# A change to a kernel

A Trainium2 kernel in raw Bass. Each change is traced through the code before it is run; then its result is given, and at the end why.

## The inputs

From the reference program:

~~~python
D_MODEL = 1024
BATCH = 1
SEQ = 512
DEPTH = 1
MEM_LEN = 256
FOX_HEADS = 8
FOX_HEAD_DIM = 64
DSA_HEADS = 8
DSA_HEAD_DIM = 64
IDX_HEADS = 8
IDX_DIM = 64
MEM_HEADS = 4
MEM_HEAD_DIM = 128
BRANCH_WIDTH = 512
N_BRANCHES = 3
D_FF = 2816
ROPE_THETA = 10000.0
Q_BLOCK = 128
TOPK_MAX = 256
EPS = 1e-6
SPLIT_SIZES = (
    BRANCH_WIDTH, BRANCH_WIDTH, BRANCH_WIDTH,
    FOX_HEADS,
    BRANCH_WIDTH, DSA_HEAD_DIM, DSA_HEAD_DIM,
    IDX_HEADS * IDX_DIM, IDX_DIM, IDX_HEADS,
    BRANCH_WIDTH,
    N_BRANCHES * D_MODEL,
)
SPLIT_POINTS = tuple(int(v) for v in np.cumsum(SPLIT_SIZES)[:-1])
D_IN = int(sum(SPLIT_SIZES))
D_MIX = D_MODEL
C_CONV = D_MIX // 2
C_POOL = D_MIX - C_CONV
CONV_HEADS = 8
CONV_WIDTH = 31
POOL_WINDOWS = (2, 4, 8, 16)
N_POOL_GROUPS = len(POOL_WINDOWS)
POOL_GROUP = C_POOL // N_POOL_GROUPS
D_IN_2 = 2 * C_CONV + C_POOL
D_FF_2 = ((8 * D_MODEL // 3 + 255) // 256) * 256
RMS_EPS = 1e-6
LN_EPS = 1e-5
_drawn_inputs = setup_inputs
def setup_inputs(seed=0):
    out = dict(first_inputs(seed))
    for name, value in second_inputs(seed + 1).items():
        if name != "x":
            out[name + "_2"] = value
    return out
def setup_inputs(seed=0):
    import zlib
    import numpy as np
    out = dict(_drawn_inputs(seed))
    spreads = {}
    factors = {'ffn1_norm': 4.72,
     'mix_norm': 4.511,
     'mem_norm': 8.0,
     'fox_q_norm': 8.0,
     'fox_k_norm': 8.0,
     'dsa_q_norm': 8.0,
     'dsa_k_norm': 8.0,
     'mem_q_norm': 8.0,
     'mem_k_norm': 8.0,
     'ffn2_norm': 6.614,
     'b_in_2': 38.186,
     'b_dw_2': 20.163,
     'ln_g_2': 84.683,
     'ln_b_2': 200.0,
     'g_mix_2': 8.0,
     's_pool_2': 8.0,
     'g_ffn_2': 8.0}
    for name, (base, spread) in spreads.items():
        noise = np.random.default_rng([zlib.crc32(name.encode()), seed]).standard_normal(out[name].shape)
        drawn = base * np.exp(spread * noise) if base else spread * noise
        out[name] = __import__('jax').numpy.asarray(drawn.astype(out[name].dtype))
    for name, factor in factors.items():
        out[name] = (out[name] * factor).astype(out[name].dtype)
    return out
~~~

## The kernel

This version passes the check below. Parts that the changes do not touch are left out, as marked.

~~~python
from contextlib import ExitStack
import numpy as np
import concourse.bass as bass
from concourse import mybir
ALU = mybir.AluOpType
ACT = mybir.ActivationFunctionType
F32 = mybir.dt.float32
F32R = mybir.dt.float32r
I32 = mybir.dt.int32
P = 128
D = 1024
S = 512
MEM = 256
DK = D // P
BW = 512
BK = BW // P
HEADS = 8
HD = 64
# ... lines 19 to 23 left out
TAPS = 31
# ... lines 25 to 28 left out
MASKED = -1.0e30
TAKEN = -3.0e38
TURN_RAD = float(2 * np.pi)
TURN_PARTS = (6.28125, 0.0019378662109375, -2.562999725341797e-06, 3.968374517882012e-09)
ROUNDER = 1.5 * 2.0 ** 23
# ... lines 34 to 39 stand in the diff
N_GU, N_DN, N_IN, N_BR, N_WO, N_IN2, N_WO2 = 2 * FC, FC, len(IN_STEPS) + GATES, 12, 8, 12, 8
U_GU1 = 0
U_DN1 = U_GU1 + N_GU
U_IN = U_DN1 + N_DN
U_BR = U_IN + N_IN
# ... lines 45 to 64 left out
NV = sum(n for _, n in VEC_COLS.values())
# ... lines 66 to 71 left out
ITEMS = ([("idx", h, q, (q + 1) * P) for q in range(1, QB) for h in range(HEADS)]
# ... lines 73 to 95 left out
def build(nc, T):
    ctx = ExitStack()
    with ctx:
# ... lines 99 to 106 left out
        raw = at("raw_weights", [P, RING, DK * P], F32)
        wl = at("weights_low", [P, RING, DK * P], F32R, raw_at)
        wh = at("weights_high", [P, RING, DK * P], F32R)
        h = at("residual", [P, DK, S], F32)
        x_at = base[0]
        xh = at("input_high", [P, DK, S], F32R)
        xl = at("input_low", [P, DK, S], F32R)
# ... lines 114 to 148 left out
        vec = at("vectors", [P, NV], F32)
        ident = at("identity", [P, P], F32)
        ones = at("ones", [P, P], F32)
        bd = at("ones_by_head", [P, P], F32)
        cmask = at("causal_mask", [P, S], F32)
# ... lines 154 to 158 left out
        km = at("mem_k", [P, 4, MEM], F32)
# ... lines 160 to 169 left out
        tiles = [at(f"tile{i}", [P, S], F32) for i in range(9)]
        ident_r = at("identity_rounded", [P, P], F32R)
        mask_r = at("causal_mask_rounded", [P, P], F32R, big + 28 * K2 + 1536)
        assert base[0] <= 229368, base[0]
        def v(name, c=0):
            o = VEC_COLS[name][0] + c
            return vec[:, o:o + 1]
# ... lines 177 to 194 left out
        bank = [ctx.enter_context(nc.psum_tensor(f"bank{i}", [P, S], F32)) for i in range(8)]
        sems = {}
        def sem(name):
            if name not in sems:
                sems[name] = ctx.enter_context(nc.semaphore(name))
            return sems[name]
        raw_loaded = [sem(f"raw_loaded{i}") for i in range(RING)]
        high_done, low_done, unit_done = sem("high_done"), sem("low_done"), sem("unit_done")
        t_in, sq_in, halves = [tiles[i] for i in (0, 1, 2, 5)], tiles[3:5], tiles[6:8]
        soft, probs_t, cum = [*tiles[2:5], tiles[8]], tiles[5:7], tiles[8]
        fbias = [tiles[0], tiles[1], cos, sin]
        score_banks = bank[2:5]
        proj = [bank[0], bank[1], bank[7]]
        pooled = tiles[4:8]
        ln_sq = [tiles[0][:, :], tiles[1][:, :], tiles[2][:, :], tiles[3][:, :]]
        tap_sums, conv_bank, maps = {0: bank[2], 1: bank[4]}, bank[6], [bank[5], bank[4]]
        NORM = ("fq", "fk", "dk", "dq", "mq", "km")
        ROPE = ("iq", "ik", "dq", "dk")
        TURN = ("fv", "vm", "ik", "dk")
        INPUTS = ("ffn1", "mix", "ffn2", "mix2", "ffn3", "final")
        NORMS = ("ffn1", "mix", "mem", "ffn2", "mix2", "ln", "ffn3", "final")
        def fed(name, m):
            return INPUTS.index(name) * DK + m + 1
# ... lines 218 to 224 stand in the diff
            return sum(k in kinds for k in steps[:j + 1])
        def chunk_of(steps, j):
            return steps[:j].count(steps[j])
        def tokens(kind):
            return MEM if kind in ("km", "vm") else S
        def heads(kind):
            return 1 if kind in ("mq", "km") else 2
# ... lines 232 to 240 left out
        def chunk_parts(c):
            return (och[:, c - 8, :], ocl[:, c - 8, :]) if c >= 8 else (xh[:, c, :], xl[:, c, :])
# ... lines 243 to 249 left out
        POOL_SQUARES = 5
        MEM_STEP = 0
        SEARCH0 = HEADS // 2
        def gate_unit(g):
            return U_IN + len(IN_STEPS) + g
        def gates_at(n):
            return [g for g in range(GATES) if GATE_STEP[g] + 1 == n]
        def stacked_part(c, b, s):
            return stacked[s * BLOCK:(s + 1) * BLOCK, STACK * (c - 1) + b, TAPS - s:TAPS - s + S]
        def glu_part(c, b):
            return glu[b * BLOCK:(b + 1) * BLOCK, c, TAPS - 1:]
# ... lines 261 to 277 stand in the diff
                    for s in range(RING):
                        sp.wait_ge(unit_done, i * RING + (s - RING + 1))
                        sp.dma_start(raw[:, s, :], T["weights"][bass.ds(i * RING + s, 1)].rearrange("a p n -> p (a n)")
                                     ).then_inc(raw_loaded[s], 16)
            weights(1, U_IN2 // RING)
            for u in range(U_IN2 // RING * RING, U_WO2 // RING * RING + 2 * RING):
                sp.wait_ge(unit_done, u - RING + 1)
                sp.dma_start(raw[:, u % RING, :], T["weights"][u]).then_inc(raw_loaded[u % RING], 16)
                for c in STACKED:
                    if u == U_IN2 + 2 * c + 6:
                        sp.wait_ge(sem("glu_done"), c + 1)
                        for b in range(STACK // 2):
                            for s in range(STACK):
                                sp.dma_start(stacked_part(c, b, s), glu_part(c, b)).then_inc(sem(f"stacked_low{c}"), 16)
            weights(U_WO2 // RING + 2, UNITS // RING)
            for m in range(DK):
                sp.wait_ge(sem("out_ready"), m + 1)
                sp.dma_start(T["out_t"][:, m, :], out_t[:, m, :]).then_inc(sem("out_stored"), 16)
            sp.wait_ge(sem("out_stored"), 16 * DK)
# ... lines 297 to 302 stand in the diff
            def low_parts(first, end):
                start, stop = -(-first // RING), end // RING
                for u in range(first, start * RING):
                    low_part(u)
                with pool.Fori(start, stop) as i:
                    for s in range(RING):
                        low_part(s, i)
                for u in range(stop * RING, end):
                    low_part(u)
            added_up = [0]
            def add_square(total, square):
                pool.tensor_tensor(total, total, square, ALU.add).then_inc(sem("squares_added"), 1)
                added_up[0] += 1
                pool.wait_ge(sem("squares_added"), added_up[0])
            def add_squares(name):
# ... lines 318 to 327 stand in the diff
                m = j - MEM_STEP - 4
                if 1 <= m < DK:
                    pool.wait_ge(sem("mem_square"), m + 1)
                    add_square(mem_in[:, 0, :], mem_in[:, m, :])
                i = j - 2
                if IN_STEPS[i] in NORM:
                    k, n = upto_step(IN_STEPS, NORM, i), tokens(IN_STEPS[i])
                    pool.wait_ge(sem("in_square_high"), k)
                    pool.tensor_tensor(sq_low[k % 2][:, 0:n], sq_in[k % 2][:, 0:n], sq_high[k % 2][:, 0:n].bitcast(F32),
                                       ALU.subtract).then_inc(sem("in_square_low"), 1)
            for g in range(GATES):
                low_part(gate_unit(g) + 2)
                pool.wait_ge(sem("gates_out"), g + 1)
                pool.tensor_tensor(gate_slot(g), gate_slot(g), rstd[:, :], ALU.mult).then_inc(sem("gates_scaled"), 1)
            low_parts(U_BR + 2, U_GU2 + 2)
            add_squares("ffn2")
            low_parts(U_GU2 + 2, U_IN2 + 2)
            add_squares("mix2")
            low_parts(U_IN2 + 2, U_GU3 + 2)
            add_squares("ffn3")
            low_parts(U_GU3 + 2, UNITS)
            add_squares("final")
        @block.tensor
        def _(pe):
            def products(out, u, k, rh, rl, start, stop):
                w = slice(k * P, (k + 1) * P)
# ... lines 354 to 364 stand in the diff
                    if first and m == held[0]:
                        pe.wait_ge(sem(held[1]), held[2])
                    mm = products(bank[m][:, :], u, m, rh, rl, bool(first), False)
                mm.then_inc(unit_done, 1)
            def spread_last(name, u, first, second):
                pe.wait_ge(low_done, u + 2)
                for m in range(DK):
                    mm = products(bank[m][:, :], u, m, *first, False, False)
                    if m == DK - 1:
                        mm.then_inc(unit_done, 1)
                    mm = products(bank[m][:, :], u + 1, m, *second, False, True)
                    mm.then_inc(sem(f"{name}_gathered") if m < DK - 1 else unit_done, 1)
            def pair_start(name, u0, out0, out1):
                for k in range(DK + 3):
# ... lines 379 to 386 stand in the diff
                                pe.wait_ge(sem("residual_added"), added(name, 1))
# ... lines 388 to 398 stand in the diff
                mm.then_inc(sem("norm_sum"), 1)
            def spread_factor(name):
                pe.wait_ge(sem("norm_inverse"), nth(name))
                for b in range(QB):
                    mm = pe.matmul(bank[5][:, b * P:(b + 1) * P], root[:, 1, b:b + 1].to_broadcast([P, P]),
                                   ident[:, :], start=True, stop=True)
# ... lines 405 to 413 stand in the diff
                        for g in range(2):
                            project(u0 + 2 * c + g, bank[2 * c + g][:, :], xh, xl, i * 4 + (u0 + 2 * c + g + 1))
            def down(name, feed, u0):
                pe.wait_ge(sem(f"{feed}_factor"), 1)
                pe.wait_ge(sem(f"{name}_split"), 3)
                for f in range(2):
                    spread_unit(u0 + f, hh[:, f, :], hl[:, f, :], u0 + f + 1, first=(4, 5, 6, 7, 0, 1, 2, 3) if f == 0 else (), held=(0, f"{name}_banks", FC))
                pe.wait_ge(sem(f"{name}_split"), FC)
                with pe.Fori(0, (FC - 6) // 4) as i:
                    for c in range(4):
                        f = bass.ds(i * 4 + (c + 2), 1)
                        spread_unit(u0 + 2 + c, hh[:, f, :].rearrange("p a n -> p (a n)"),
                                    hl[:, f, :].rearrange("p a n -> p (a n)"), i * 4 + (u0 + c + 3))
                pe.wait_ge(sem(f"{name}_split"), FC + 1)
                for f in range(FC - 4, FC - 2):
                    spread_unit(u0 + f, hh[:, f, :], hl[:, f, :], u0 + f + 1)
                spread_last(name, u0 + FC - 2, (hh[:, FC - 2, :], hl[:, FC - 2, :]), (hh[:, FC - 1, :], hl[:, FC - 1, :]))
            def stepped(fill):
                n_steps = len(IN_STEPS)
                for j in range(2, n_steps + FLUSH):
                    if j == 2:
                        pair_start("mix", U_IN, proj[0][:, :], proj[1][:, :])
                    if j < n_steps:
# ... lines 437 to 443 left out
                        rh, rl = (mem_h, mem_l) if n == MEM else (xh, xl)
# ... lines 445 to 481 left out
                    if j == MEM_STEP + 11:
                        pe.wait_ge(sem("squares_added"), squares("mix") + DK - 1)
                        for b in range(MEM // P):
                            mm = pe.matmul(bank[6][:, b:b + 1], mem_in[:, 0, b * P:(b + 1) * P], ones[:, 0:1],
                                           start=True, stop=True)
                        mm.then_inc(sem("norm_sum"), 1)
                    if j == MEM_STEP + 12:
                        pe.wait_ge(sem("norm_inverse"), nth("mem"))
                        for b in range(MEM // P):
# ... lines 491 to 496 stand in the diff
                for g in range(GATES):
                    u = gate_unit(g)
                    if g == 0:
                        pe.wait_ge(sem("in_taken"), len(IN_STEPS))
                    for k in range(DK):
                        for part in range(3):
                            if k == 0 and part == 0:
                                pe.wait_ge(low_done, u + 1)
                                if g >= 2:
                                    pe.wait_ge(sem("gates_out"), g - 1)
                            w = slice(k * P, (k + 1) * P)
                            mm = pe.matmul(bank[g % 2][:, :], (wl if part == 1 else wh)[:, u % RING, w],
                                           (xl if part == 2 else xh)[:, k, :],
                                           start=(k == 0 and part == 0), stop=(k == DK - 1 and part == 2))
                            if k == DK - 1 and part == 2:
                                mm.then_inc(unit_done, 1)
                            elif g == GATES - 1 and part == 2:
# ... lines 514 to 530 left out
            def scores(p):
                kind, _, _, ext = ITEMS[2 * p]
# ... lines 533 to 539 left out
                for part in range(parts):
                    for n in (2 * p, 2 * p + 1):
                        left, right = score_operands(n)
                        cols = slice(part * size, part * size + size)
# ... lines 544 to 591 left out
            def branch(m, n):
# ... lines 593 to 596 left out
                for k in range(BK):
                    b = (m * 3 + n) * BK + k
                    if b % DK == 0:
                        pe.wait_ge(low_done, U_BR + b // DK + 1)
                    if m == 0:
                        pe.wait_ge(sem("out_split"), n * BK + k + 1)
                    rh, rl, o = ((xh, xl, 0), (xh, xl, 4), (och, ocl, 0))[n]
                    mm = products(bank[3 * (m % 2) + n][:, :], U_BR + b // DK, b % DK,
                                  rh[:, o + k, :], rl[:, o + k, :], k == 0, k == BK - 1)
                    if b % DK == DK - 1:
                        mm.then_inc(unit_done, 1)
# ... lines 608 to 672 left out
            def pool_half(first, end):
                for b in range(first, end):
                    u, (k, m) = U_WO2 + b // DK, POOL_HALF[b]
                    if b % DK == 0:
                        pe.wait_ge(low_done, u + 1)
# ... lines 678 to 684 left out
                    if b % DK == DK - 1:
                        mm.then_inc(unit_done, 1)
# ... lines 687 to 721 left out
            gate_up("g3", "ffn3", U_GU3)
            down("g3", "ffn3", U_DN3)
            pe.wait_ge(sem("residual_added"), added("final", 4))
            sums("final")
            pe.wait_ge(sem("residual_added"), added("final", 5))
            spread_factor("final")
        @block.scalar
        def _(act):
            def high(u, i=None):
                wait, trip = (lambda c: c) if i is None else (lambda c: i * 4 + c), u // RING + 1
                act.wait_ge(raw_loaded[u % RING], 16 * trip if i is None else i * 16 + 16 * trip)
                if u >= RING or i is not None:
                    act.wait_ge(unit_done, wait(u - RING + 1))
                act.copy(wh[:, u % RING, :], raw[:, u % RING, :]).then_inc(high_done, 1)
# ... lines 736 to 745 stand in the diff
                               ).then_inc(sem("norm_root"), 1)
            def feed(name, gain, u_last):
                after(u_last)
                for m in range(DK):
                    act.wait_ge(sem("residual_added"), added(name, m))
                    feed_chunk(name, gain, m)
            def take_gates(n, cast=True):
                for g in gates_at(n):
                    if cast:
                        after(gate_unit(g))
                    act.wait_ge(unit_done, gate_unit(g) + 1)
                    act.copy(gate_slot(g), bank[g % 2][:, :]).then_inc(sem("gates_out"), 1)
            def stepped():
                n_steps = len(IN_STEPS)
                for j in range(n_steps + FLUSH):
                    take_gates(j - n_steps - FLUSH)
                    if j < n_steps:
                        after(U_IN + j)
# ... lines 764 to 775 left out
                    if 0 <= i < n_steps and IN_STEPS[i] in NORM:
# ... lines 777 to 779 left out
                        act.activation(norm_banks[k % 2][:, 0:n], norm_banks[k % 2][:, 0:n], ACT.Sqrt, bias=eps[:, 0:1],
                                       scale=float(heads(kind)) / P).then_inc(sem("in_rooted"), 1)
                    if j == 2:
# ... lines 783 to 785 left out
                        act.activation(forget[:, 1], forget[:, 1], ACT.Exp, scale=-1.0).then_inc(sem("act_own"), 1)
# ... lines 787 to 801 left out
                    if 0 <= i < n_steps and IN_STEPS[i] in ROPE:
# ... lines 803 to 809 left out
                        for to in range(0, HD if kind in ("dk", "ik") else P, half):
                            of = to + (half if to % HD == 0 else -half)
                            mm = act.copy(halves[k % 2][to:to + half, :], t_in[i % 4][of:of + half, :])
                        mm.then_inc(sem("in_rotated"), 1)
                    if j == 7:
                        act.wait_ge(sem("forget_out"), 1)
                        act.dma_start(T["forget_sums"], cum[0:HEADS, :]).then_inc(sem("forget_stored"), 16)
                    for t, step in ((ki, 0), (kd, IN_STEPS.index("dk"))):
                        if j == step + 4:
                            act.wait_ge(sem("in_roped"), upto_step(IN_STEPS, ROPE, step))
                            act.dma_start(t[HD:P, :], t[0:HD, :]).then_inc(sem("shared_keys"), 16)
# ... lines 821 to 834 stand in the diff
                        act.copy(hh[:, f, :].rearrange("p a n -> p (a n)"), tiles[2 + c][:, :]
                                 ).then_inc(sem(f"{name}_high"), 1)
                pair(None)
                with act.Fori(1, FC // 2) as i:
                    pair(i)
            def rotary_tables():
# ... lines 841 to 844 left out
                act.activation(cos[:, :], turns[:, :], ACT.Sin, bias=eps[:, 2:3], scale=-1.0
                               ).then_inc(sem("sine"), 1)
            def down(u0, loads=(), between=None):
                for f in range(2):
                    after(u0 + f)
                if between:
                    between()
                with act.Fori(0, (FC - 6) // 4) as i:
                    for c in range(4):
                        after(u0 + 2 + c, i)
                for f in range(FC - 4, FC - 2):
                    after(u0 + f)
# ... lines 857 to 871 stand in the diff
            feed("mix", "mix_norm", U_IN - 1)
            stepped()
            def bias(hd):
                act.dma_start(fbias[hd % 4][:, :], T["forget_sums"][hd, :].partition_broadcast(P)
# ... lines 876 to 882 left out
            def take_turned(p):
                for n in (2 * (p - TURN_LAG), 2 * (p - TURN_LAG) + 1):
# ... lines 885 to 888 left out
                    act.copy(probs_t[s % 2][:, 0:ext], bank[5 + s % 2][:, 0:ext]).then_inc(sem("turned_out"), 1)
            for p in range(LAST):
# ... lines 891 to 910 left out
                if ends_chunk(p - WEIGH_LAG):
                    c = chunk_id(2 * (p - WEIGH_LAG))
                    act.wait_ge(sem("weighed"), 2 * (p - WEIGH_LAG - IDX_PAIRS) + 2)
                    act.copy(chunk_home(c), heads_bank[:, :]).then_inc(sem("heads_out"), 1)
# ... lines 915 to 922 left out
                for c in SPLITS.get(p, ()):
# ... lines 924 to 926 left out
                    elif c == DK - 1:
                        act.wait_ge(unit_done, U_BR)
                    else:
                        act.wait_ge(sem("out_split"), 8)
                    act.copy(chunk_parts(c)[0], chunk_home(c)).then_inc(sem("out_high"), 1)
# ... lines 932 to 943 left out
            for u in range(U_BR, U_BR + N_BR):
                if u >= U_BR + 2:
                    after(u)
                for m in range(DK):
                    if U_BR + (12 * m + 11) // DK == u:
                        act.wait_ge(sem("merge_summed"), m + 1)
                        act.copy(mgh[:, m, :], tiles[3 + m % 2][:, :]).then_inc(sem("merged_high"), 1)
# ... lines 951 to 972 left out
            def map_high(i):
                g = WINDOW_OF[i]
                act.wait_ge(sem("pool_out"), i + 1)
                act.copy(wo2_high[:, 4 + g, :], ymix_pool[:, g, :]).then_inc(sem("mixed_high"), 1)
# ... lines 977 to 1002 left out
            for c in range(4):
                act.wait_ge(sem("centred"), c + 1)
                act.activation(ln_sq[c], conv[:, c, :], ACT.Square).then_inc(sem("ln_square"), 1)
# ... lines 1006 to 1010 left out
            for c in range(4):
# ... lines 1012 to 1014 left out
                act.copy(wo2_high[:, c, :], ymix[:, c, :]).then_inc(sem("mixed_high"), 1)
# ... lines 1016 to 1025 left out
        def _(dve):
# ... lines 1027 to 1031 left out
            def low(name, gain, m):
                dve.wait_ge(sem("input_high"), fed(name, m))
                dve.scalar_tensor_tensor(out=xl[:, m, :], in0=h[:, m, :], scalar=v(gain, m),
                                         in1=xh[:, m, :].bitcast(F32), op0=ALU.mult, op1=ALU.subtract
                                         ).then_inc(sem("input_low"), 1)
# ... lines 1037 to 1039 left out
            def total_squares(name):
                for i, m in enumerate((*range(POOL_SQUARES + 1, DK), 0)):
                    if m:
                        dve.wait_ge(sem("input_square"), fed(name, m))
                    else:
                        dve.wait_ge(sem("squares_added"), squares(name))
# ... lines 1046 to 1054 stand in the diff
                dve.wait_ge(sem(f"{name}_factor"), 1)
            def feed(name, gain, gathered, u_last, share, parts=True):
                for m in range(DK):
                    if m < DK - 1:
                        dve.wait_ge(sem(f"{gathered}_gathered"), m + 1)
                    else:
                        dve.wait_ge(unit_done, u_last + 1)
                    dve.scalar_tensor_tensor(out=h[:, m, :], in0=bank[m][:, :], scalar=share,
                                             in1=h[:, m, :], op0=ALU.mult, op1=ALU.add
                                             ).then_inc(sem("residual_added"), 1)
                    if parts and m:
                        low(name, gain, m - 1)
                if parts:
                    low(name, gain, DK - 1)
            def gate_up(name, u0):
                dve.sem_inc(sem(f"{name}_split"), 1)
                with dve.Fori(0, FC // 2) as i:
                    for c in range(2):
                        one = i * 2 + (c + 1)
                        dve.wait_ge(unit_done, i * 4 + (u0 + 2 * c + 1))
                        dve.tensor_tensor(tiles[c][:, :], bank[2 * c][:, :], rstd[:, :], ALU.mult
                                          ).then_inc(sem(f"{name}_gate"), 1)
                        dve.wait_ge(unit_done, i * 4 + (u0 + 2 * c + 2))
                        dve.wait_ge(sem(f"{name}_split"), one)
                        dve.tensor_tensor(tiles[2 + c][:, :], bank[2 * c + 1][:, :], rstd[:, :], ALU.mult
                                          ).then_inc(sem(f"{name}_banks"), 1)
                        dve.wait_ge(sem(f"{name}_silu"), one)
                        dve.wait_ge(sem(f"{name}_banks"), one)
                        dve.tensor_tensor(tiles[2 + c][:, :], tiles[2 + c][:, :], tiles[c][:, :], ALU.mult
                                          ).then_inc(sem(f"{name}_act"), 1)
                        dve.wait_ge(sem(f"{name}_high"), one)
                        f = bass.ds(i * 2 + c, 1)
                        dve.tensor_tensor(hl[:, f, :].rearrange("p a n -> p (a n)"), tiles[2 + c][:, :],
                                          hh[:, f, :].rearrange("p a n -> p (a n)").bitcast(F32), ALU.subtract
                                          ).then_inc(sem(f"{name}_split"), 1)
            def stepped():
                n_steps = len(IN_STEPS)
                for j in range(n_steps + FLUSH):
                    if j - MEM_STEP == 12:
                        inverse("mem", MEM // P)
                    if j < n_steps:
# ... lines 1096 to 1101 left out
                        dve.wait_ge(unit_done, U_IN + j + 1)
# ... lines 1103 to 1106 left out
                    if 0 <= i < n_steps and IN_STEPS[i] in TURN:
# ... lines 1108 to 1110 left out
                        src = bank[4 + k % 2][:, 0:n].rearrange("p (b f) -> p b f", f=P)
                        if kind in ("fv", "vm"):
                            dst = fv if kind == "fv" else vm
                            dve.tensor_copy(dst[:, :, c * P:(c + 1) * P], src).then_inc(sem("in_turned_out"), 1)
                        elif kind == "dk":
                            dve.tensor_copy(dv[:, :, :], src[:, :, 0:HD]).then_inc(sem("in_turned_out"), 1)
# ... lines 1117 to 1125 left out
                    if 0 <= i < n_steps and IN_STEPS[i] in NORM:
# ... lines 1127 to 1130 left out
                        gain = ({"f": "fox_", "d": "dsa_", "m": "mem_", "k": "mem_"}[kind[0]]
# ... lines 1132 to 1138 left out
                    if i >= 0 and IN_STEPS[i] in ROPE:
# ... lines 1140 to 1146 left out
                        dve.tensor_tensor(out, t, halves[k % 2][0:m, :], ALU.add).then_inc(sem("in_roped"), 1)
# ... lines 1148 to 1154 left out
                    if j == 2:
                        dve.wait_ge(sem("forget_ln"), 1)
                        dve.scalar_tensor_tensor(out=forget[:, 0].rearrange("p b h -> p (b h)"),
                                                 in0=forget[:, 0].rearrange("p b h -> p (b h)"), scalar=0.0,
                                                 in1=forget[:, 1].rearrange("p b h -> p (b h)"),
                                                 op0=ALU.min, op1=ALU.subtract).then_inc(sem("forget_logs"), 1)
# ... lines 1161 to 1164 left out
                    if 0 <= m < DK:
                        dve.wait_ge(sem("mem_high"), m + 1)
                        dve.scalar_tensor_tensor(out=mem_l[:, m, :], in0=mem_in[:, m, :], scalar=v("mem_norm", m),
                                                 in1=mem_h[:, m, :].bitcast(F32), op0=ALU.mult, op1=ALU.subtract
                                                 ).then_inc(sem("mem_low"), 1)
                    if m == 12:
# ... lines 1171 to 1187 stand in the diff
            own(dve.tensor_scalar(turns_raw[:, :], ang[:, :], 1.0 / TURN_RAD, ROUNDER, ALU.mult, ALU.add))
            own(dve.tensor_scalar(turns[:, :], turns_raw[:, :], -ROUNDER, None, ALU.add))
            for part in TURN_PARTS:
                own(dve.scalar_tensor_tensor(out=ang[:, :], in0=turns[:, :], scalar=-part, in1=ang[:, :],
                                             op0=ALU.mult, op1=ALU.add))
# ... lines 1193 to 1195 left out
            for to in range(0, P, HD):
                half = slice(to, to + HD // 2)
                dve.tensor_scalar(sin[half, :], sin[half, :], -1.0, None, ALU.mult).then_inc(sem("sine_signed"), 1)
            feed("mix", "mix_norm", "g1", U_IN - 1, 0.5)
            factor("mix")
            dve.wait_ge(sem("sine_signed"), P // HD)
            dve.tensor_copy(bd_r[:, :], bd[:, :]).then_inc(sem("ones_rounded"), 1)
            dve.tensor_copy(ones_r[:, :], ones[:, :]).then_inc(sem("ones_rounded"), 1)
# ... lines 1204 to 1212 left out
            def shift(n):
                kind, hd, q, ext = ITEMS[n]
                s, c = n - N_IDX, n % 4
                if kind == "fox":
                    add = fbias[hd % 4][:, 0:ext]
                    dve.wait_ge(sem(f"bias_loaded{hd % 4}"), 16 * (hd // 4 + 1))
                elif kind == "dsa":
                    add = kept(q) if q else cmask[:, S - P:S]
                else:
                    add = cmask[:, 0:ext]
# ... lines 1223 to 1225 left out
                dve.tensor_tensor_reduce(soft[n % 4][:, 0:ext], score_banks[n % 3][:, 0:ext], add, -1.0, 3.0e38,
                                         ALU.add, ALU.min, stat[:, 0, c:c + 1]).then_inc(sem("shifted"), 1)
# ... lines 1228 to 1236 left out
            dve.tensor_copy(mask_r[:, :], cmask[:, S - P:S]).then_inc(sem("mask_rounded"), 1)
            pending = []
            for p in range(LAST + 1):
                for n in (2 * p, 2 * p + 1):
                    if n < N_IDX:
                        kind, hd, q, ext = ITEMS[n]
                        dve.wait_ge(sem("relu_done"), n + 1)
                        dve.scalar_tensor_tensor(out=kept(q), in0=soft[n % 4][:, 0:ext], scalar=iw[:, q, hd:hd + 1],
                                                 in1=kept(q) if hd else cmask[:, S - ext:S],
                                                 op0=ALU.mult, op1=ALU.add).then_inc(sem("idx_added"), 1)
# ... lines 1247 to 1265 left out
            for m in range(DK):
                dve.wait_ge(sem("gate_ready"), 3 * (m + 1))
                if m % 2:
                    dve.wait_ge(unit_done, U_BR + (12 * m + 11) // DK + 1)
# ... lines 1270 to 1285 left out
            dve.wait_ge(unit_done, U_DN2 + 18)
# ... lines 1287 to 1303 left out
            def windows(i):
# ... lines 1305 to 1308 left out
                src, shift_by, k = pool_in[:, g, :], 1, 0
                while shift_by < width:
                    dst = (psum_a, psum_b)[k % 2]
                    own(dve.tensor_tensor(dst[:, PADW:], src[:, PADW:], src[:, PADW - shift_by:PADW - shift_by + S],
                                          ALU.add))
                    src, shift_by, k = dst, shift_by * 2, k + 1
# ... lines 1315 to 1321 left out
            def taps():
                for c, count in DVE_TAPS.items():
                    for k in range(count):
                        w, src, total = v("w_dw_2", c * TAPS + k), glu[:, c, k:k + S], tap_sums[c][:, :]
# ... lines 1326 to 1335 left out
            def merge():
                dve.wait_ge(sem("taps_summed"), 2)
                dve.wait_ge(sem("taps_gathered"), 1)
                dve.tensor_tensor(conv[:, 1, :], conv[:, 1, :], conv_bank[:, :], ALU.add).then_inc(sem("taps_merged"), 1)
# ... lines 1340 to 1345 left out
            for j, kind in enumerate(IN2_STEPS):
                c = chunk_of(IN2_STEPS, j)
                out = {"a": tiles[c % 2][:, :], "s": sig[:, c % 2, :], "p": pool_in[:, c, PADW:]}[kind]
                dve.wait_ge(unit_done, U_IN2 + j + 1)
                dve.tensor_tensor(out, proj[j % 3][:, :], rstd[:, :], ALU.mult).then_inc(sem("in2_taken"), 1)
                if kind == "s":
# ... lines 1352 to 1356 left out
                    dve.scalar_tensor_tensor(out=glu[:, c, TAPS - 1:], in0=tiles[c % 2][:, :],
                                             scalar=v("b_in_2", c), in1=sig[:, c % 2, :],
                                             op0=ALU.add, op1=ALU.mult).then_inc(sem("glu_done"), 1)
# ... lines 1360 to 1373 left out
            def add_ln_square(c):
                dve.wait_ge(sem("ln_square"), c + 1)
                dve.tensor_tensor(ln_sq[0], ln_sq[0], ln_sq[c], ALU.add).then_inc(sem("ln_squares_added"), 1)
# ... lines 1377 to 1420 left out
def in_units(w, w_mem):
# ... lines 1422 to 1424 left out
    cols = {"ik": np.concatenate([ik, ff, iw, pad], axis=1), "dk": np.concatenate([dk, dv], axis=1),
# ... lines 1426 to 1438 left out
def vectors(a):
# ... lines 1440 to 1463 left out
def constants():
    i = np.arange(P)
    ident = np.eye(P, dtype=np.float32)
# ... lines 1467 to 1473 left out
def kernel(**inputs):
# ... lines 1475 to 1494 left out
    T = {n: nc.dram_tensor(n, x.shape, mybir.dt.from_np(x.dtype), kind="ExternalInput").ap()
         for n, x in arrays.items()}
    T["out_t"] = nc.dram_tensor("out_t", (P, DK, S), F32, kind="ExternalOutput").ap()
    T["forget_sums"] = nc.dram_tensor("forget_sums", (HEADS, S), F32, kind="Internal").ap()
# ... lines 1499 to 1502 left out
~~~

## The check

Each version is built for the chip and then run in the instruction-level simulator with its race detector on. The run must end, and the outputs must be finite and agree with the reference within bounds. A version can fail by a data race, a semaphore race, a deadlock, NaN or inf, wrong values, a read of memory that it has not written, or a refusal by the build. The simulator fills memory that was never written with NaN and refuses most reads of bytes that still belong to an earlier tile.

## Change 1, to the kernel above

~~~diff
--- before.py
+++ after.py
@@ -34,6 +34,11 @@
 PI_BELOW = 3.1415925
 RING = 4
 LEAD = 2
+FIRST = ((0, slice(0, 2 * P)), (0, slice(2 * P, 4 * P)), (1, slice(0, 4 * P)), (0, slice(4 * P, 8 * P)),
+         (1, slice(4 * P, 8 * P)))
+FIRST_AT = (0, 2, 3, 4, 6)
+DVE_LOWS = 4
+WARM = 7
 IN_STEPS = (["ik"] + ["fq"] * 4 + ["fk"] * 4 + ["iq", "mq", "iq", "dq"] + ["fv", "km", "vm", "dq"] * 3
             + ["fv", "km", "vm", "dk", "mq", "iq", "mq", "mq", "iq"])
 GATES = 3 * DK
@@ -218,7 +223,9 @@
         def added(name, m):
             return fed(name, m) - DK
         def squares(name):
-            return (INPUTS.index(name) + 1) * (POOL_SQUARES - 1) + (DK - 1) * (name not in ("ffn1", "mix"))
+            return INPUTS.index(name) * (POOL_SQUARES - 1) + (DK - 1) * (name != "mix")
+        def totalled(name):
+            return DK - 1 + INPUTS.index(name) * (DK - POOL_SQUARES)
         def nth(name):
             return NORMS.index(name) + 1
         def upto_step(steps, kinds, j):
@@ -261,17 +268,31 @@
         block = ctx.enter_context(nc.Block())
         @block.sync
         def _(sp):
-            sp.dma_start(raw[:, 0, :], T["weights"][0]).then_inc(raw_loaded[0], 16)
-            sp.dma_start(vec[:, :], T["vectors"]).then_inc(sem("vectors_loaded"), 16)
-            for c in range(4):
-                sp.dma_start(h[:, 2 * c:2 * c + 2, :], T["x_t"][:, 2 * c:2 * c + 2, :]).then_inc(sem(f"x_loaded{c}"), 16)
-                if c == 0:
-                    sp.dma_start(raw[:, 1, :], T["weights"][1]).then_inc(raw_loaded[1], 16)
-            for dst, src in ((ident, "identity"), (ones, "ones"), (bd, "ones_by_head"),
-                             (cmask, "causal_mask")):
+            def first_x(m):
+                sp.dma_start(h[:, m, :], T["x_t"][:, m, :]).then_inc(sem(f"x_loaded{m}"), 16)
+            def constant(dst, src):
                 sp.dma_start(dst[:, :], T[src]).then_inc(sem("constants_loaded"), 16)
-            for u in range(2, RING):
-                sp.dma_start(raw[:, u, :], T["weights"][u]).then_inc(raw_loaded[u], 16)
+            def first_weights(part):
+                u, cols = FIRST[part]
+                sp.dma_start(raw[:, u, cols], T["weights"][u, :, cols]
+                             ).then_inc(raw_loaded[u] if part >= 3 else sem(f"first_raw{part}"), 16)
+            first_weights(0)
+            first_x(0)
+            first_weights(1)
+            first_x(2)
+            first_weights(2)
+            first_weights(3)
+            first_x(4)
+            first_weights(4)
+            for m in range(5, DK):
+                first_x(m)
+            sp.dma_start(raw[:, 2, :], T["weights"][2]).then_inc(raw_loaded[2], 16)
+            sp.dma_start(vec[:, DK:], T["vectors"][:, DK:]).then_inc(sem("vectors_loaded"), 16)
+            constant(ident, "identity")
+            constant(ones, "ones")
+            sp.dma_start(raw[:, 3, :], T["weights"][3]).then_inc(raw_loaded[3], 16)
+            constant(bd, "ones_by_head")
+            constant(cmask, "causal_mask")
             sp.dma_start(pos[:, :], T["positions"]).then_inc(sem("positions_loaded"), 16)
             def weights(first, end):
                 with sp.Fori(first, end) as i:
@@ -297,6 +318,9 @@
         @block.gpsimd
         def _(pool):
             def low_part(u, i=None):
+                if i is None and u == DVE_LOWS:
+                    pool.wait_ge(low_done, DVE_LOWS)
+                    pool.wait_ge(sem("squares_totalled"), DK - 1)
                 pool.wait_ge(high_done, u + 1 if i is None else i * RING + (u + 1))
                 pool.tensor_tensor(wl[:, u % RING, :], raw[:, u % RING, :], wh[:, u % RING, :].bitcast(F32),
                                    ALU.subtract).then_inc(low_done, 1)
@@ -318,10 +342,7 @@
                 for m in range(1, POOL_SQUARES):
                     pool.wait_ge(sem("input_square"), fed(name, m))
                     add_square(tiles[0][:, :], tiles[m][:, :])
-            low_part(0)
-            low_part(1)
-            add_squares("ffn1")
-            low_parts(2, U_IN + 2)
+            low_parts(DVE_LOWS, U_IN + 2)
             add_squares("mix")
             for j in range(2, len(IN_STEPS) + 2):
                 low_part(U_IN + j)
@@ -354,11 +375,14 @@
                 pe.matmul(out, wh[:, u % RING, w], rh, start=start, stop=False)
                 pe.matmul(out, wl[:, u % RING, w], rh, start=False, stop=False)
                 return pe.matmul(out, wh[:, u % RING, w], rl, start=False, stop=stop)
-            def project(u, out, rh, rl, low_at, n=S):
+            def project(u, out, rh, rl, low_at, n=S, inside=None, behind=None):
                 pe.wait_ge(low_done, low_at)
                 for k in range(DK):
                     mm = products(out, u, k, rh[:, k, 0:n], rl[:, k, 0:n], k == 0, k == DK - 1)
-                mm.then_inc(unit_done, 1)
+                    if k == DK - 1:
+                        mm.then_inc(unit_done, 1)
+                    if k == behind:
+                        inside()
             def spread_unit(u, rh, rl, low_at, first=(), held=(None,)):
                 pe.wait_ge(low_done, low_at)
                 for m in first or range(DK):
@@ -379,8 +403,16 @@
                     for unit, out, c in ((u0, out0, k), (u0 + 1, out1, k - 3)):
                         if not 0 <= c < DK:
                             continue
-                        if c == 0:
-                            pe.wait_ge(low_done, unit + 1)
+                        if name != "ffn1":
+                            if c == 0:
+                                pe.wait_ge(low_done, unit + 1)
+                        else:
+                            for part, (of, cols) in enumerate(FIRST):
+                                if of == unit and cols.start == c * P:
+                                    if part < 3:
+                                        pe.wait_ge(sem("first_low"), part + 1)
+                                    else:
+                                        pe.wait_ge(low_done, unit + 1)
                         if unit == u0:
                             pe.wait_ge(sem("input_low"), fed(name, c))
                             if c == 0 and name != "ffn1":
@@ -388,11 +420,12 @@
                         mm = products(out, unit, c, xh[:, c, :], xl[:, c, :], c == 0, c == DK - 1)
                         if c == DK - 1:
                             mm.then_inc(unit_done, 1)
-                sums(name)
+                if name != "ffn1":
+                    sums(name)
             def sums(name):
                 if name == "ffn1":
                     pe.wait_ge(sem("constants_loaded"), 16 * 4)
-                pe.wait_ge(sem("squares_totalled"), (INPUTS.index(name) + 1) * (DK - POOL_SQUARES))
+                pe.wait_ge(sem("squares_totalled"), totalled(name))
                 for b in range(QB):
                     mm = pe.matmul(bank[4][:, b:b + 1], tiles[0][:, b * P:(b + 1) * P], ones[:, 0:1],
                                    start=True, stop=True)
@@ -405,9 +438,13 @@
                 mm.then_inc(sem("norm_spread"), 1)
             def gate_up(name, feed, u0):
                 pair_start(feed, u0, bank[0][:, :], bank[1][:, :])
-                spread_factor(feed)
-                project(u0 + 2, bank[2][:, :], xh, xl, u0 + 3)
-                project(u0 + 3, bank[3][:, :], xh, xl, u0 + 4)
+                if feed == "ffn1":
+                    project(u0 + 2, bank[2][:, :], xh, xl, u0 + 3, inside=lambda: sums(feed), behind=DK - 1)
+                    project(u0 + 3, bank[3][:, :], xh, xl, u0 + 4, inside=lambda: spread_factor(feed), behind=2)
+                else:
+                    spread_factor(feed)
+                    project(u0 + 2, bank[2][:, :], xh, xl, u0 + 3)
+                    project(u0 + 3, bank[3][:, :], xh, xl, u0 + 4)
                 with pe.Fori(1, FC // 2) as i:
                     for c in range(2):
                         pe.wait_ge(sem(f"{name}_banks"), i * 2 + (c - 1))
@@ -491,6 +528,9 @@
                             mm = pe.matmul(bank[6][:, b * P:(b + 1) * P], root[:, 1, b:b + 1].to_broadcast([P, P]),
                                            ident[:, :], start=True, stop=True)
                         mm.then_inc(sem("norm_spread"), 1)
+            pe.wait_ge(sem("zeroed"), 1)
+            for _ in range(WARM):
+                pe.matmul(bank[7][:, 0:MEM], km[:, 0, 0:P], km[:, 0, :], start=True, stop=True)
             gate_up("g1", "ffn1", U_GU1)
             down("g1", "ffn1", U_DN1)
             def gate_products():
@@ -736,10 +776,14 @@
             def after(u, i=None):
                 if u + LEAD < UNITS:
                     high(u + LEAD, i=i)
+            def feed_high(gain, m):
+                act.activation(xh[:, m, :], h[:, m, :], ACT.Copy, scale=v(gain, m)).then_inc(sem("input_high"), 1)
+            def feed_square(m):
+                act.activation(tiles[m][:, :], h[:, m, :], ACT.Square).then_inc(sem("input_square"), 1)
             def feed_chunk(name, gain, m):
                 if gain:
-                    act.activation(xh[:, m, :], h[:, m, :], ACT.Copy, scale=v(gain, m)).then_inc(sem("input_high"), 1)
-                act.activation(tiles[m][:, :], h[:, m, :], ACT.Square).then_inc(sem("input_square"), 1)
+                    feed_high(gain, m)
+                feed_square(m)
             def feed_root(name, src, n=QB, count=D, bias=0):
                 act.wait_ge(sem("norm_sum"), nth(name))
                 act.activation(root[:, 0, 0:n], src[:, 0:n], ACT.Sqrt, bias=eps[:, bias:bias + 1], scale=1.0 / count
@@ -821,14 +865,16 @@
             def gate_up(name, feed_name, u0):
                 def pair(i):
                     for c in range(2):
-                        after(u0 + 2 * c, i)
+                        if u0 or i is not None:
+                            after(u0 + 2 * c, i)
                         if c == 0 and i is None:
                             feed_root(feed_name, bank[4])
-                            after(u0 + 1)
+                            if u0:
+                                after(u0 + 1)
                         one = (0 if i is None else i * 2) + (c + 1)
                         act.wait_ge(sem(f"{name}_gate"), one)
                         act.activation(tiles[c][:, :], tiles[c][:, :], ACT.Silu).then_inc(sem(f"{name}_silu"), 1)
-                        if c or i is not None:
+                        if i is not None or (u0 and c):
                             after(u0 + 2 * c + 1, i)
                         act.wait_ge(sem(f"{name}_act"), one)
                         f = bass.ds(i * 2 + c, 1) if i is not None else slice(c, c + 1)
@@ -857,15 +903,28 @@
                 for dst, src, name in loads:
                     act.dma_start(dst, T[src]).then_inc(sem(name), 16)
                 after(u0 + FC - 2)
-            high(0)
+            act.dma_start(vec[:, 0:DK], T["vectors"][:, 0:DK]).then_inc(sem("gains_loaded"), 16)
+            for m in (1, 3):
+                act.dma_start(h[:, m, :], T["x_t"][:, m, :]).then_inc(sem(f"x_loaded{m}"), 16)
+            for m in range(DK):
+                if m in FIRST_AT:
+                    part = FIRST_AT.index(m)
+                    u, cols = FIRST[part]
+                    act.wait_ge(raw_loaded[u] if part >= 3 else sem(f"first_raw{part}"), 16)
+                    act.copy(wh[:, u, cols], raw[:, u, cols]).then_inc(high_done if part >= 3 else sem("first_high"), 1)
+                if m == 0:
+                    act.wait_ge(sem("gains_loaded"), 16)
+                act.wait_ge(sem(f"x_loaded{m}"), 16)
+                feed_high("ffn1_norm", m)
+            high(2)
+            act.wait_ge(sem("eps_set"), 4)
             act.wait_ge(sem("vectors_loaded"), 16)
             for m in range(DK):
-                if m % 2 == 0:
-                    act.wait_ge(sem(f"x_loaded{m // 2}"), 16)
-                feed_chunk("ffn1", "ffn1_norm", m)
-                if m == 1:
-                    high(1)
-            act.wait_ge(sem("eps_set"), 4)
+                if m == 5:
+                    high(3)
+                feed_square(m)
+            high(4)
+            high(5)
             gate_up("g1", "ffn1", U_GU1)
             down(U_DN1, ((mem_in[:, :, :], "mem_t", "mem_loaded"), (tri[:, :], "triangle", "triangle_loaded")),
                  rotary_tables)
@@ -1046,9 +1105,21 @@
                     total = tiles[POOL_SQUARES] if m else tiles[0]
                     dve.tensor_tensor(total[:, :], tiles[POOL_SQUARES][:, :], tiles[m][:, :], ALU.add
                                       ).then_inc(sem("squares_totalled"), 1)
-                    dve.wait_ge(sem("squares_totalled"), INPUTS.index(name) * (DK - POOL_SQUARES) + i + 1)
+                    dve.wait_ge(sem("squares_totalled"), totalled(name) - (DK - POOL_SQUARES) + i + 1)
+            def total_first_squares():
+                for m in range(1, DK):
+                    dve.wait_ge(sem("input_square"), fed("ffn1", m))
+                    if m == 5:
+                        dve.wait_ge(high_done, 4)
+                        first_low(3, slice(0, DK * P)).then_inc(low_done, 1)
+                    dve.tensor_tensor(tiles[0][:, :], tiles[0][:, :], tiles[m][:, :], ALU.add
+                                      ).then_inc(sem("squares_totalled"), 1)
+                    dve.wait_ge(sem("squares_totalled"), m)
             def factor(name):
-                total_squares(name)
+                if name == "ffn1":
+                    total_first_squares()
+                else:
+                    total_squares(name)
                 inverse(name)
                 dve.wait_ge(sem("norm_spread"), nth(name))
                 dve.tensor_copy(rstd[:, :], bank[5][:, :]).then_inc(sem(f"{name}_factor"), 1)
@@ -1171,17 +1242,32 @@
                         dve.wait_ge(sem("norm_spread"), nth("mem"))
                         dve.tensor_copy(mem_rstd[:, :], bank[6][:, 0:MEM]).then_inc(sem("mem_factor"), 1)
                         dve.wait_ge(sem("mem_factor"), 1)
+            dve.memset(km[:, 0, :], 0.0).then_inc(sem("zeroed"), 1)
             for c, val in enumerate((EPS, LN_EPS, float(np.pi / 2), 1.0)):
                 dve.memset(eps[:, c:c + 1], val).then_inc(sem("eps_set"), 1)
+            def first_low(u, cols):
+                return dve.tensor_tensor(wl[:, u, cols], raw[:, u, cols], wh[:, u, cols].bitcast(F32), ALU.subtract)
+            for m in range(DK):
+                if m in FIRST_AT:
+                    part = FIRST_AT.index(m)
+                    if part >= 3:
+                        dve.wait_ge(high_done, part - 2)
+                        first_low(*FIRST[part]).then_inc(low_done, 1)
+                    else:
+                        dve.wait_ge(sem("first_high"), part + 1)
+                        first_low(*FIRST[part]).then_inc(sem("first_low"), 1)
+                if m == 0:
+                    dve.wait_ge(sem("gains_loaded"), 16)
+                low("ffn1", "ffn1_norm", m)
+            dve.wait_ge(high_done, 3)
+            first_low(2, slice(0, DK * P)).then_inc(low_done, 1)
+            factor("ffn1")
+            gate_up("g1", U_GU1)
+            dve.wait_ge(sem("constants_loaded"), 16 * 4)
+            dve.tensor_copy(ident_r[:, :], ident[:, :])
             dve.wait_ge(sem("vectors_loaded"), 16)
             for name, scale in (("fox_q_norm", HD ** -0.5), ("dsa_q_norm", HD ** -0.5), ("mem_q_norm", P ** -0.5)):
                 own(dve.tensor_scalar(v(name), v(name), scale, None, ALU.mult))
-            for m in range(DK):
-                low("ffn1", "ffn1_norm", m)
-            dve.wait_ge(sem("constants_loaded"), 16 * 4)
-            dve.tensor_copy(ident_r[:, :], ident[:, :])
-            factor("ffn1")
-            gate_up("g1", U_GU1)
             dve.wait_ge(sem("positions_loaded"), 16)
             own(dve.tensor_copy(turns[:, :], pos[:, :]))
             own(dve.tensor_scalar(ang[:, :], turns[:, :], v("inv_freq"), None, ALU.mult))
~~~

### Trace

1. The diff in order.
 - New constants `FIRST`, `FIRST_AT`, `DVE_LOWS = 4`, `WARM = 7`.
 - `squares` is recounted and `totalled` is added.
 - SP splits the first weights into five parts (`first_raw0..2`, then `raw_loaded[0]`, `raw_loaded[1]`), splits `h` by chunk, and loads `vec[:, DK:]` alone.
 - Pool's `low_part` gains two waits; Pool drops units 0 to 3 and the ffn1 squares, and starts at `low_parts(DVE_LOWS, U_IN + 2)`.
 - PE: `project` gains `inside`/`behind`, `pair_start` waits on `first_low`, `sums` moves behind unit 2, `spread_factor` moves inside unit 3, and seven warm matmuls write `bank[7]`.
 - ACT: gains DMA, `h` chunks 1 and 3, part copies, `high(2)` to `high(5)` issued early, and skips in `gate_up`.
 - DVE: `km` memset, `first_low` for units 0 to 3, `total_first_squares`, and constants handled later.

2. Part counts. Parts 0, 1, 2 raise `first_high` to 1, 2, 3 and `first_low` to 1, 2, 3. Part 3 (unit 0, columns 4P to 8P) raises `high_done` to 1 and `low_done` to 1; part 4 raises both to 2. DVE waits `high_done, part - 2`, which is 1 and 2. PE meets unit 0 at c = 0, 2, 4 and unit 1 at c = 0, 4, with waits `first_low` 1, 2, 3 and `low_done` 1, 2. Every column therefore has its wait. `wl` lies on `raw`, and each part is copied to `wh` before the subtraction overwrites it.

3. Do the skipped `after` calls lose a unit? For `u0 = 0` in `pair(None)` the skipped ones are `after(0..3)`, that is `high(2)` to `high(5)`. All four are issued before `gate_up`. `high(4)` waits `raw_loaded[0]` at 32 and `unit_done` at 1; part 3 gave the first 16, unit 4's load gives the second. For i = 1, `after(0, i)` is `high(2, i)`, unit 6, with `raw_loaded[2]` at 32. The sequence is unbroken.

4. Square counts. DVE makes seven additions for ffn1, and `totalled("ffn1") = 7`. For mix `totalled = 10`, and the three additions wait 8, 9, 10. Pool makes four for mix and `squares("mix") = 4`; with seven memory additions and four for ffn2 the total is 15, matching `2 * 4 + 7`. These agree.

5. Is there a cycle between PE, ACT and DVE? PE's `sums` needs seven totals; DVE at m = 5 waits `input_square` 6 and `high_done` 4. ACT issues `high(3)` just before `feed_square(5)`, and neither needs PE. `high(4)` and `high(5)` need `unit_done` 1 and 2, from `pair_start`, which needs only DVE's earlier work. `feed_root` follows `norm_sum`, and `spread_factor` inside unit 3 follows the inverse. The chain moves forward.

6. New reads. Warm matmuls read `km[:, 0, :]` after `zeroed`; both operands are F32, and the output is 256 columns of one bank. `gains_loaded` precedes the first `v("ffn1_norm", m)`, provided those gains occupy the first eight columns of `vec`; the `VEC_COLS` lines are left out. `constants_loaded` at 64 is all four loads, so a shared semaphore is harmless there. `eps_set` is awaited before `feed_root`.

7. Now `low_done`, which has two incrementing engines: DVE for units 0 to 3, Pool from unit 4. The handover is guarded by `if i is None and u == DVE_LOWS:` with `pool.wait_ge(low_done, DVE_LOWS)`. Does that line run? In `low_parts(4, U_IN + 2)`, `start, stop = -(-first // RING), end // RING` gives `start = 1`. The leading loop `for u in range(first, start * RING)` is `range(4, 4)`, which is empty. Unit 4 is produced by `pool.Fori(start, stop)` through `low_part(s, i)`, with u = 0 and i a register. `i is None` is false, so neither wait is emitted. In the trailing loop u starts at `stop * RING`, far above 4. No other call gives u = 4. The guard is dead.

8. Does something else order Pool's first increment after DVE's third and fourth? Pool's only wait is `high_done` at `i * RING + 1 = 5`. That is ACT's `high(4)`, behind `feed_square(7)`, `raw_loaded[0]` at 32 and `unit_done` at 1. SP loads unit 4 on `unit_done` 1 as well. `unit_done` 1 is raised by PE at unit 0, c = 7, whose wait is `input_low` 8. DVE raises that in `low("ffn1", "ffn1_norm", 7)`, before `first_low(2, ...)` and before unit 3's `first_low` in `total_first_squares`. DVE's increments 1 and 2 are therefore ordered before Pool's, while 3 and 4 are not. `high_done` 3 and 4 come from ACT and say nothing of DVE's progress.

9. The consequence. PE's `project(u0 + 2, ...)` waits `low_done` at 3 and `project(u0 + 3, ...)` at 4. The value 3 can be reached by Pool's increment for unit 4 in place of DVE's. PE could then read `wl` slot 2 while DVE has yet to write it. The Trainium skill's architecture page describes the engines as independent processors, ordered only through semaphores, so DVE's place in its own queue does not bind Pool. In practice unit 4's DMA and copy are slow, so the timing would probably give right numbers; the ambiguity of the wait remains on every schedule.

10. The other missing wait, `squares_totalled` at 7 on Pool, guards no data visible here: Pool's next use of `tiles[0]` is mix, behind `input_square` counts that follow the whole first stage. It adds nothing to the finding.

11. Weighing. Parts, counts, skips and operands hold together. The fault is the guard that never reaches the instruction stream, leaving DVE and Pool to increment `low_done` unordered while PE waits at 3. The semaphore race should be reported first; a data race on slot 2 is the same fault seen through memory. The remaining doubt is whether the detector objects when the simulated timing keeps the increments in the intended order. The forecast is a semaphore race.

Verdict before the run: it fails with a semaphore race (chance of passing: 17 in 100).

### Result

The version failed with a semaphore race.

~~~text
SemaphoreRace: Pool (I-338) increments semaphore 105:low_done from 4 to 5 and is not ordered after PE (I-824)'s wait for it >= 3, which can be met by DVE (I-8236) (incremented it to 3) and also by this update: on hardware the wait may pass after either.
~~~

## Trying a fix

Step 7 found it: the guard for `DVE_LOWS` never reaches the `Fori` form of unit 4. Hence Pool (I-338), raising `low_done` 4 to 5, is unordered against PE (I-824), waiting for >= 3, and DVE (I-8236), which made 3. The two waits belong ahead of `low_parts`.

~~~diff
--- before.py
+++ after.py
@@ -319,7 +319,4 @@
         def _(pool):
             def low_part(u, i=None):
-                if i is None and u == DVE_LOWS:
-                    pool.wait_ge(low_done, DVE_LOWS)
-                    pool.wait_ge(sem("squares_totalled"), DK - 1)
                 pool.wait_ge(high_done, u + 1 if i is None else i * RING + (u + 1))
                 pool.tensor_tensor(wl[:, u % RING, :], raw[:, u % RING, :], wh[:, u % RING, :].bitcast(F32),
@@ -343,4 +340,6 @@
                     pool.wait_ge(sem("input_square"), fed(name, m))
                     add_square(tiles[0][:, :], tiles[m][:, :])
+            pool.wait_ge(low_done, DVE_LOWS)
+            pool.wait_ge(sem("squares_totalled"), DK - 1)
             low_parts(DVE_LOWS, U_IN + 2)
             add_squares("mix")
~~~

Pool's first increment now follows all four DVE increments, so it is ordered after every one that PE's waits for 3 and 4 count. DVE reaches `low_done` 4 and `squares_totalled` 7 from ACT's `high(3)` and `feed_square` calls, none of which needs Pool, so no cycle arises. Counts stay unchanged. The remaining risk is a second fault in the rearranged start that this race hid, such as one resting on a left-out line. Chance of passing: 87 in 100.

The patched version passed the check.

The pass confirms that Pool needed the handover ahead of `low_parts`: DVE's split stays, and the ambiguity of `low_done` is cured rather than hidden. It was not run on a chip. The `squares_totalled` wait was not tested alone and orders more than this fault needs: the subtraction of unit 4 can no longer overlap the last ffn1 additions. No other printed `low_part` call had the slip.

## Why change 1 failed

A later increment is safe for a wait for at least a count if it is ordered after the wait or after the increments that the wait counted. Before the change Pool alone raised `low_done`, and each increment followed the last in its own stream.

On a chip, if DVE lagged, PE could read `wl` slot 2 before it is written; the Trainium skill's architecture page says engines are ordered only by semaphores. Not run; unlikely at these timings.

The trace in hindsight. Steps 7 to 9 decided it: the dead guard, no order through `high_done` 5, and the ambiguous wait at 3. The message settles step 11's doubt: the checker objects even though Pool's increment was the fifth.

Step 9 holds for the wait at 3: after DVE's first two increments Pool's may be the third.

Step 6 rested on the left-out `VEC_COLS` lines, as it said; the patched version keeps that access and passed. Step 10's missing `squares_totalled` wait is now emitted, ahead of `low_parts`.

To carry over. When part of a semaphore's increments moves to another engine, check that each increment of the one engine which a wait does not count is ordered after that wait or after the increments that it counts. Where a handover wait is to give that order, check that it is actually emitted: run the loop bounds and see whether the guarded unit falls in the unrolled part or inside the `Fori`.
